# A change to a kernel

A Trainium2 kernel in Tile. Each change is traced through the code before it is run; then its result is given, and at the end why.

## The inputs

From the reference program:

~~~python
D_MODEL = 1024
BATCH = 1
SEQ = 512
DEPTH = 2
CHUNK = 64
Q_BLOCK = 128
EPS = 1e-6
MLA_HEADS = 6
MLA_Q_RANK = 256
MLA_KV_RANK = 128
MLA_NOPE = 64
MLA_ROPE = 32
MLA_V = 64
ROPE_THETA = 10000.0
DIFF_HEADS = 6
DIFF_QK = 32
DIFF_V = 2 * DIFF_QK
CH_HEADS = 4
CH_HD = 64
CH_LEFT = 8
CH_BAND = (CH_LEFT + 1) * CHUNK
REL_MAX = 256
N_REL = REL_MAX + CHUNK
MLA_WIDTH = MLA_HEADS * MLA_V
DIFF_WIDTH = DIFF_HEADS * DIFF_V
CH_WIDTH = CH_HEADS * CH_HD
MIX_WIDTH = MLA_WIDTH + DIFF_WIDTH + CH_WIDTH
IN_MLA = MLA_Q_RANK + MLA_KV_RANK + MLA_ROPE
IN_DIFF = 2 * DIFF_HEADS * 2 * DIFF_QK + DIFF_HEADS * DIFF_V
IN_CH = 3 * CH_WIDTH
IN_WIDTH = IN_MLA + IN_DIFF + IN_CH
D_FF = 2816
CONV_W = 3
DEPTH_2 = 1
N_HEADS_ATTN = 8
HEAD_DIM = 64
D_ATTN = N_HEADS_ATTN * HEAD_DIM
D_SSM = D_MODEL // 2
SSM_GROUP = 16
N_SSM_GROUPS = D_SSM // SSM_GROUP
SSM_STATE = 64
DT_MIN = 1e-3
DT_MAX = 1e-1
N_EXPERT_GROUPS = 4
EXPERTS_PER_GROUP = 8
TOP_K = 2
D_EXPERT = D_MODEL // 4
def setup_inputs(seed=0):
    out = dict(first_inputs(seed))
    for name, value in second_inputs(seed + 1).items():
        if name != "x":
            out[name + "_2"] = value
    return out
def setup_inputs(seed=0):
    import zlib
    import numpy as np
    out = dict(_drawn_inputs(seed))
    spreads = {}
    factors = {'mla_q_norm': 3.001,
     'mla_kv_norm': 2.957,
     'diff_norm': 3.172,
     'mla_out_norm': 2.887,
     'chunk_out_norm': 4.49,
     'norm_mix_g_2': 2.827,
     'q_norm_g_2': 7.855,
     'k_norm_g_2': 5.667,
     'ssm_A_re_2': 64.0,
     'ssm_B_im_2': 2.765,
     'ssm_C_re_2': 2.673,
     'b_router_group_2': 29.057,
     'b_router_expert_2': 8.0,
     'ssm_C_im_2': 2.835,
     'norm_ffn_g_2': 3.905}
    for name, (base, spread) in spreads.items():
        noise = np.random.default_rng([zlib.crc32(name.encode()), seed]).standard_normal(out[name].shape)
        drawn = base * np.exp(spread * noise) if base else spread * noise
        out[name] = __import__('jax').numpy.asarray(drawn.astype(out[name].dtype))
    for name, factor in factors.items():
        out[name] = (out[name] * factor).astype(out[name].dtype)
    return out
~~~

## The kernel

This version passes the check below. Parts that the changes do not touch are left out, as marked.

~~~python
import math
from contextlib import ExitStack
import numpy as np
import concourse.bass as bass
import concourse.tile as tile
from concourse import mybir
F32 = mybir.dt.float32
F32R = mybir.dt.float32r
BF16 = mybir.dt.bfloat16
F16 = mybir.dt.float16
I32 = mybir.dt.int32
AF = mybir.ActivationFunctionType
OP = mybir.AluOpType
AX = mybir.AxisListType
PSUM = bass.MemoryType.PSUM
DRAM = bass.MemoryType.DRAM
S = 512
D = 1024
KD = 8
EPS = 1e-6
NEG = -1e30
LAYERS = 2
MIX1 = "f4 f1 f0 f2 n1 f3 q0 f7 n3 f5 f8 n4 n0 q1 f6 f9 f10 f11 n9 a2 n7 a7 q2 a3 a5 q3 n6 a0 n10 a6 a1 a4"
MIX2 = "u0 y0 u1 u2 u3 A0 y1 y2 g0 g1 y3 p0 g2 g3 p1 A1 g4 p2 g5 A2 p3 p4 p5 A3 g6 p6 g7 p7"
NQK = 18
EARLY = (2, 3)
XPRI = 1000
FIRST = (2, 4)
ORDER = "c1 c0 M0 M1 C0 M2 d0 m C1 l0 d1 D0 l1 n d2 D1 w0 o0 w1 l2 w2 D2 w3 w4 w5 o1 w6 o2 w7"
DFF = 2816
KF = DFF // 128
QOFF = [0, 128, 384, 768]
QW = 1280
ROPE_INV = [
# ... lines 35 to 39 left out
_C = {}
_o = 0
for _n, _w in (("ident", 128), ("ones", 1), ("half", 2),
               ("inv", 1), ("sgn", 1), (None, 0),
               ("hsgn", 1), ("hneg", 1), ("iota", 64), ("npow", 16), ("dmask", 128)):
    if _n is None:
        NCST = _o
        continue
    _C[_n] = (_o, _w)
    _o += _w
NALL = _o
CAP = 96
NEX = 4
NLIST = 16
NRAW = (6, 2, 0, 1)
AHEAD = 2
CHAIN = 2
EXTRA = 29
ORDERED = (mybir.EngineType.PE, mybir.EngineType.Activation, mybir.EngineType.DVE, mybir.EngineType.Pool, mybir.EngineType.SP)
MOE = "s P4 m Q4 g0 P5 h3 Q5 g1 t a b H0 X l3 g2 L0 H1 d0 Z L1 y0 d1 H2 L2 y1 g3"
RW1 = (0, 0, 0, 0, 0, 0, 0, 0)
RW2 = (1, 1, 1, 1, 1, 1, 0, 2)
NHB = 22
RW = 100
def _constants():
    c = np.zeros((128, NALL), np.float32)
    i = np.arange(128)
    def put(name, a):
        o, w = _C[name]
        c[:, o:o + w] = a
# ... lines 70 to 86 left out
_M = {}
# ... lines 88 to 91 left out
NMC = _o
def _moe_constants():
    c = np.zeros((128, NMC), np.float32)
    i = np.arange(128)
    def put(name, a):
        o, w = _M[name]
        c[:, o:o + w] = a
# ... lines 99 to 102 left out
    put("te", np.tile(np.arange(32), NEX))
# ... lines 104 to 106 left out
def _mtiles(w, cols):
    k = w.shape[0] // 128
    n = len(cols) // 128
    a = w[:, np.asarray(cols)]
    return np.ascontiguousarray(a.reshape(k, 128, n, 128).transpose(2, 1, 0, 3)).reshape(n, 128, k * 128)
def _cols(v):
    return np.ascontiguousarray(v.reshape(-1, 128).T)
SP1 = {"attn": 0, "mq": 8, "mkv": 10, "diff": 11, "mout": 14, "cout": 17, "ffn": 19, "cw": 27, "cb": 27 + 132}
# ... lines 115 to 117 left out
def _host(inp):
# ... lines 119 to 126 left out
    wp, wu, wo1, wo2, wfi, wfo, sp, tb = [], [], [], [], [], [], [], []
# ... lines 128 to 179 left out
    a["sp2"] = np.concatenate([
        _cols(f["final_norm"]), _cols(f["norm_mix_g_2"][0]), _cols(f["norm_ffn_g_2"][0]),
        np.tile(f["q_norm_g_2"][0], 2)[:, None], np.tile(f["k_norm_g_2"][0], 2)[:, None], bf], 1)
    def two(x, y):
        return np.concatenate([x, y], 0)
# ... lines 185 to 190 left out
    a["i512"] = np.ascontiguousarray(np.broadcast_to(np.arange(512, dtype=np.float32), (128, 512)))
    wr = np.concatenate([f["w_router_group_2"][0], f["w_router_expert_2"][0]], 1)
    a["wr"] = np.ascontiguousarray(wr.reshape(KD, 128, 36).transpose(1, 0, 2)).reshape(128, KD * 36)
    a["br"] = np.concatenate([f["b_router_group_2"][0], f["b_router_expert_2"][0]]).reshape(1, 36)
    gu = np.concatenate([f["w_expert_gate_2"][0], f["w_expert_up_2"][0]], 2).reshape(32, 2, 4, 128, 512)
    dn = f["w_expert_down_2"][0].reshape(32, 1, 2, 128, 1024)
    a["we"] = np.concatenate([gu.transpose(0, 1, 3, 2, 4).reshape(32, 2, 128, 2048),
                              dn.transpose(0, 1, 3, 2, 4).reshape(32, 1, 128, 2048)], 1)
    a["ssdt"] = f["ssm_log_dt_2"].reshape(1, 32)
    a["ssd"] = f["ssm_D_2"].reshape(1, 512)
    return a
BUFS = {"vf": 1, "xs": 2, "sqa": 1, "PT": 6, "E": 4, "B": 2, "V": 2, "u": 5, "lp": 1, "sm": 8, "rs": 8, "ss": 8, "od": 1, "ofd": 2, "xh": 2, "xl": 2, "ye": 3, "raw0": NRAW[0], "raw1": NRAW[1], "raw2": NRAW[2], "raw3": NRAW[3], "mh": 7, "ml": 6, "yo": 2, "ind": 1, "xr": 4, "ud": 4, "fd": 1, "xrd": 1, "stab": 1, "sl": 7, "ix": 7, "yb": 1, "ld": 1, "Bd": 1, "hld": 16, "vd": 8, "gad": 1, "ya": 4, "gs": 8, "ga": 3, "wr": 1, "rsel": 1}
def prior(offset):
    def deco(f):
        def g(self, *a, **k):
            with self.tc.high_priority(offset=offset):
                return f(self, *a, **k)
        return g
    return deco
class K:
    def __init__(self, tc, A, out, stop=None, dbg=None):
        self.tc, self.nc, self.A, self.out = tc, tc.nc, A, out
        self.stop, self.dbg = stop, dbg
        self.n = 0
        self.turn = 0
    def T(self, pool, shape, dt, tag):
        self.n += 1
        return pool.tile(shape, dt, tag=tag, name=f"{tag}_{self.n}", bufs=BUFS.get(tag))
    def run(self):
        nc, tc = self.nc, self.tc
        with ExitStack() as c:
            e = c.enter_context
            self.cp = e(tc.tile_pool(name="cp", bufs=1))
            self.dr = e(tc.tile_pool(name="dr", bufs=2, space=DRAM))
            self.pacc = e(tc.tile_pool(name="pacc", bufs=2, space=PSUM))
            self.ps = e(tc.tile_pool(name="ps", bufs=2, space=PSUM))
            self.pt = e(tc.tile_pool(name="pt", bufs=3, space=PSUM))
            self.po = e(tc.tile_pool(name="po", bufs=1, space=PSUM))
            self.late = ExitStack()
            with ExitStack() as c2:
                e = c2.enter_context
                self.smp = e(tc.tile_pool(name="smp", bufs=6))
                self.wfp = e(tc.tile_pool(name="wfp", bufs=3))
                self.wsp = e(tc.tile_pool(name="wsp", bufs=2))
                self.xp = e(tc.tile_pool(name="xp", bufs=2))
                self.rp = e(tc.tile_pool(name="rp", bufs=1))
                self.hb = e(tc.tile_pool(name="hb", bufs=NHB))
                self.spp = e(tc.tile_pool(name="spp", bufs=2))
# ... lines 239 to 244 left out
    def psum(self, pool, tag, shape=(128, 512)):
        return self.T(pool, list(shape), F32, tag)
    def split(self, hi, lo, src, scale=None):
        nc = self.nc
        if scale is None:
            nc.scalar.activation(hi, src, AF.Copy)
            nc.vector.tensor_tensor(lo, src, hi.bitcast(F32), op=OP.subtract)
        else:
            nc.scalar.activation(hi, src, AF.Copy, scale=scale)
            nc.vector.scalar_tensor_tensor(lo, src, scale, hi.bitcast(F32), op0=OP.mult, op1=OP.subtract)
    def mm3(self, out, lh, rh, start, stop):
        mm = self.nc.tensor.matmul
        mm(out, lh[0], rh[0], start=start, stop=False)
        mm(out, lh[0], rh[1], start=False, stop=False)
        self.last_mm = mm(out, lh[1], rh[0], start=False, stop=stop).ins
    def weights(self, src, w=None):
        nc = self.nc
        n = src.shape[-1]
        if w is None:
            w = self.T(self.wfp, [128, 1024], F32, "w")[:, :n]
            nc.sync.dma_start(w, src)
        hi = self.T(self.wsp, [128, 1024], F32R, "wh")[:, :n]
        lo = self.T(self.wsp, [128, 1024], F32R, "wl")[:, :n]
        self.split(hi, lo, w)
        return hi, lo
    def proj(self, w, o, h, acc, first=True, last=True):
        n = len(h)
        for k in range(n):
            c = slice(o + 128 * k, o + 128 * k + 128)
            self.mm3(acc, (w[0][:, c], w[1][:, c]), h[k], first and k == 0, last and k == n - 1)
# ... lines 275 to 306 left out
    def tok_sums(self, sqs, rhs, n):
        pt = self.psum(self.pt, "t")
        for t in range(4):
            for i, sq in enumerate(sqs):
                self.nc.tensor.matmul(pt[:, n * t:n * t + n], sq[:, 128 * t:128 * t + 128], rhs,
                                      start=i == 0, stop=i == len(sqs) - 1)
        return pt[:, :4 * n]
    def rstd(self, sqs, width, scale=None):
        nc = self.nc
        pt = self.tok_sums(sqs, self.c("ones"), 1)
        v = self.T(self.smp, [128, 8], F32, "nv")[:, :4]
        nc.vector.tensor_scalar(v, pt, 1.0 / width, EPS, op0=OP.mult, op1=OP.add)
        y = self.newton(v, 4)
        if scale is not None:
            y2 = self.T(self.smp, [128, 8], F32, "ny")[:, :4]
            nc.vector.tensor_scalar(y2, y, scale, None, op0=OP.mult)
            y = y2
        return y
    @prior(1000)
    def bcast(self, y):
        pt = self.psum(self.pt, "t")
        for t in range(4):
            self.nc.tensor.matmul(pt[:, 128 * t:128 * t + 128], y[:, t:t + 1].to_broadcast([128, 128]),
                                  self.c("ident"), start=True, stop=True)
        return pt
    def bcast_sb(self, y, tag="R"):
        pt = self.bcast(y)
        r = self.T(self.rp, [128, 512], F32, tag)
        self.nc.scalar.copy(r, pt)
        return r
    def c(self, name):
        o, w = _C[name]
        if o >= NCST:
            return self.cst2[:, o - NCST:o - NCST + w]
        return self.cst[:, o:o + w]
    def setup(self):
        nc, A, cp = self.nc, self.A, self.cp
# ... lines 344 to 354 left out
        self.Bd = self.T(self.dr, [6, 128, QW], F32, "Bd")
    def positions(self, pf):
        nc, A = self.nc, self.A
        pi = self.T(self.xp, [128, 512], F32, "sq").bitcast(I32)
        nc.gpsimd.dma_start(pi, A["pos"].to_broadcast([128, 512]))
        nc.vector.tensor_copy(pf, pi)
        qi = self.T(self.smp, [128, 8], I32, "nyi")[:, :4]
        nc.gpsimd.dma_start(qi, A["pos"].rearrange("a (t p) -> p (a t)", p=128))
        posq = self.T(self.smp, [128, 4], F32, "posq")
        nc.vector.tensor_copy(posq, qi)
        nc.vector.tensor_scalar(posq, posq, -1.0, None, op0=OP.mult)
        return posq
    def rope_factors(self, pf, ang, kk):
        nc = self.nc
        R = slice(64, 128)
        nc.vector.tensor_scalar(ang[R], pf[R], self.c("inv")[R], None, op0=OP.mult)
        nc.vector.tensor_scalar(kk[R], ang[R], 1.0 / (2 * math.pi), 12582912.0, op0=OP.mult, op1=OP.add)
        nc.vector.tensor_scalar(kk[R], kk[R], 12582912.0, None, op0=OP.subtract)
        self.reduce_2pi(ang[R], kk[R])
        q = slice(64, 96)
        nc.scalar.activation(ang[q], ang[q], AF.Abs)
        nc.vector.tensor_scalar(ang[q], ang[q], -1.0, math.pi / 2, op0=OP.mult, op1=OP.add)
        nc.vector.tensor_scalar(ang[R], ang[R], math.pi, -math.pi, op0=OP.min, op1=OP.max)
        nc.scalar.activation(self.CS[R], ang[R], AF.Sin, scale=self.c("sgn")[R])
    def distances(self, pf, posq):
        nc = self.nc
        dist = self.T(self.ap, [128, QW], F32, "E")
        for t in range(4):
            n = 128 * (t + 1)
            nc.scalar.activation(dist[:, QOFF[t]:QOFF[t] + n], pf[:, :n], AF.Abs, bias=posq[:, t:t + 1])
            own = dist[:, QOFF[t] + n - 128:QOFF[t] + n]
            nc.vector.tensor_tensor(own, own, self.mchunk, op=OP.subtract)
        for h in range(6):
            B = self.T(self.ap, [128, QW], F32, "E")
            nc.vector.tensor_scalar(B, dist, -(2.0 ** (-8.0 * (h + 1) / 6)) * 32.0 ** 0.5, None, op0=OP.mult)
            nc.gpsimd.dma_start(self.Bd[h], B)
    def reduce_2pi(self, x, k):
        nc = self.nc
        rest = 2 * math.pi
        for bits in (2, 9, 17, None):
            if bits is None:
                p = float(np.float32(rest))
            else:
                p = math.floor(rest * 2.0 ** bits) / 2.0 ** bits
                rest -= p
            nc.vector.scalar_tensor_tensor(x, k, -p, x, op0=OP.mult, op1=OP.add)
    def x_in(self):
        nc, A = self.nc, self.A
        self.xd = [A["xT"][m] for m in range(KD)]
        self.hn = []
        xs = [self.T(self.hb, [128, 512], F32, "hb") for _ in range(KD)]
        self.sp = self.T(self.spp, [128, NSP1], F32, "sp")
        self.early = {}
        with self.tc.high_priority(offset=XPRI):
            for m, x in enumerate(xs):
                nc.sync.dma_start(x, self.xd[m])
                if m == 0:
                    nc.sync.dma_start(self.sp, A["sp"][0])
                if m in FIRST:
                    i = FIRST.index(m)
                    w = self.early[i] = self.T(self.wfp, [128, 1024], F32, "w")
                    nc.sync.dma_start(w, A["wp"][0, i])
        for m, x in enumerate(xs):
            self.h_tile(x, m, self.sp[:, SP1["attn"] + m:SP1["attn"] + m + 1], nc.gpsimd)
    def h_tile(self, x, m, gain, adder=None):
        nc = self.nc
        if m == 0:
            self.sqacc = self.T(self.xp, [128, 512], F32, "sqa")
            nc.scalar.activation(self.sqacc, x, AF.Square)
        else:
            sq = self.T(self.xp, [128, 512], F32, "sq")
            nc.scalar.activation(sq, x, AF.Square)
            (adder or nc.vector).tensor_tensor(self.sqacc, self.sqacc, sq, op=OP.add)
        hi = self.T(self.hb, [128, 512], F32R, "hb")
        lo = self.T(self.hb, [128, 512], F32R, "hb")
        self.split(hi, lo, x, scale=gain)
        self.hn.append((hi, lo))
    def x_new(self, x, m, gain, xd):
        self.nc.sync.dma_start(xd, x)
        self.h_tile(x, m, gain)
    def xdram(self):
        d = self.T(self.dr, [KD, 128, 512], F32, "xd")
        return [d[m] for m in range(KD)]
    @prior(200)
    def pv(self, E, vt, hd, u):
# ... lines 440 to 442 left out
        PT = {}
        for g in groups:
            bank = self.psum(self.pt, "t")
            w = 0
            for kt, off in g:
                for qt in range(kt, 4):
                    c = off + 128 * (qt - kt)
                    nc.tensor.transpose(bank[:, c:c + 128], E[:, QOFF[qt] + 128 * kt:QOFF[qt] + 128 * kt + 128], self.c("ident"))
                    w = max(w, c + 128)
            hi = self.T(self.ap, [128, 512], F32R, "PT")
            lo = self.T(self.ap, [128, 512], F32R, "PT")
            self.split(hi[:, :w], lo[:, :w], bank[:, :w])
            for kt, off in g:
                n = 512 - 128 * kt
                PT[kt] = (hi[:, off:off + n], lo[:, off:off + n])
        for i, kt in enumerate((0, 1, 3, 2)):
            c = slice(128 * kt, 512)
# ... lines 460 to 484 left out
    def softmax(self, score, sm, bias=None, scale=1.0, mask=None):
        nc = self.nc
        E = self.T(self.ap, [128, QW], F32, "E")
# ... lines 488 to 503 left out
    def sums(self):
        return self.T(self.smp, [128, 4, 2], F32, "sm")
    def recip(self, sm):
        r = self.T(self.smp, [128, 4, 2], F32, "rs")
        self.nc.vector.reciprocal(r, sm)
        return r
    def bcast2(self, f):
        pt = self.psum(self.pt, "t")
        for t in range(4):
            for h in range(2):
                self.nc.tensor.matmul(pt[64 * h:64 * h + 64, 128 * t:128 * t + 128], f[:, t, h:h + 1].to_broadcast([128, 64]),
                                      self.c("ident"), start=True, stop=True)
        return pt
    @prior(1000)
    def bcast2_(self, f):
        return self.bcast2(f)
    @prior(1000)
    def square_sums(self, u, r=None):
        nc = self.nc
        sq = self.T(self.xp, [128, 512], F32, "sq")
        nc.scalar.activation(sq, u, AF.Square)
        pt = self.tok_sums([sq], self.c("half"), 2).rearrange("p (t h) -> p t h", h=2)
        if r is None:
            return pt
        v = self.T(self.smp, [128, 4, 2], F32, "ss")
        nc.vector.tensor_tensor(v, pt, r, op=OP.mult)
        nc.vector.tensor_tensor(v, v, r, op=OP.mult)
        return v
    def layer(self, l):
        tc = self.tc
        with ExitStack() as c:
            e = c.enter_context
            self.ap = e(tc.tile_pool(name=f"ap{l}", bufs=4))
            self.qkp = e(tc.tile_pool(name=f"qk{l}", bufs=NQK))
            self.tfp = e(tc.tile_pool(name=f"tf{l}", bufs=5))
            self.attention(l)
        with ExitStack() as c:
            e = c.enter_context
            self.hp = e(tc.tile_pool(name=f"hid{l}", bufs=40))
            self.fp = e(tc.tile_pool(name=f"ffn{l}", bufs=3))
            self.ffn(l)
    def attention(self, l):
        nc, tc, A, sp = self.nc, self.tc, self.A, self.sp
        h = self.hn
        wsrc = A["wp"][l]
        HB = lambda dt=F32R: self.T(self.hb, [128, 512], dt, "hb")
        TF = lambda dt=F32: self.T(self.tfp, [128, 512], dt, "tf")
        UT = lambda: self.T(self.tfp, [128, 512], F32, "u")
        QK = lambda: self.T(self.qkp, [128, 512], F32R, "qk")
        y = self.rstd([self.sqacc], D)
        R = self.bcast_sb(y)
        lamt = TF()[:, :128]
        nc.gpsimd.dma_start(lamt, A["lam"][l].to_broadcast([128, 128]))
        lv = lamt.rearrange("p (a b c) -> p a b c", a=2, b=2)
        lp = self.T(self.smp, [128, 2, 32], F32, "lp")
        nc.vector.tensor_tensor(lp, lv[:, :, 0, :], lv[:, :, 1, :], op=OP.mult)
        ls = self.T(self.smp, [128, 2], F32, "ls")
        nc.vector.reduce_sum(ls, lp, axis=AX.X)
        le = self.T(self.smp, [128, 2], F32, "le")
        nc.scalar.activation(le, ls, AF.Exp)
        lam = self.T(self.smp, [128, 1], F32, "lam")
        lam_init = 0.8 - 0.6 * math.exp(-0.3 * l)
        nc.vector.tensor_tensor(lam, le[:, 0:1], le[:, 1:2], op=OP.subtract)
        nc.vector.tensor_scalar(lam, lam, lam_init, None, op0=OP.add)
        def gain(name, i):
            return sp[:, SP1[name] + i:SP1[name] + i + 1]
        def mtile(i):
            w = self.weights(wsrc[i], self.early.pop(i, None))
            acc = self.psum(self.ps, "s") if i in EARLY else self.psum(self.pacc, "acc")
            self.proj(w, 0, h, acc)
            return acc
        def latent(ids, name, width, scale=None):
            hl, sqs = [], []
            for j, i in enumerate(ids):
                acc = mtile(i)
                raw = TF()
                nc.vector.tensor_tensor(raw, acc, R, op=OP.mult)
                sq = self.T(self.xp, [128, 512], F32, "sq")
                nc.scalar.activation(sq, raw, AF.Square)
                sqs.append(sq)
                a, b = QK(), QK()
                self.split(a, b, raw, scale=gain(name, j))
                hl.append((a, b))
            return hl, self.rstd(sqs, width, scale)
        def spill(i):
            acc = mtile(i)
            t = TF()
            nc.vector.tensor_tensor(t, acc, R, op=OP.mult)
            hl = TF(F32R), TF(F32R)
            self.split(hl[0], hl[1], t)
            d = self.T(self.dr, [2, 128, 512], F32, "hld")
            for j in range(2):
                nc.sync.dma_start(d[j], hl[j].bitcast(F32))
            return d
        def spill_v(i):
            acc = mtile(i)
            t = TF()
            nc.vector.tensor_tensor(t, acc, R, op=OP.mult)
            d = self.T(self.dr, [128, 512], F32, "vd")
            nc.sync.dma_start(d, t)
            return d
        def spill3(i):
            return spill(i), spill(i + 1), spill_v(i + 2)
        def values(d):
            vf = self.T(self.tfp, [128, 512], F32, "vf")
            nc.sync.dma_start(vf, d)
            return self.vtile(vf)
        def norm_out(us, rs, sq, name):
            v = sq[0]
            for x in sq[1:]:
# ... lines 614 to 633 left out
        RQ = self.T(self.rp, [128, 512], F32, "RQ")
# ... lines 635 to 639 left out
        U = slice(64, 128)
# ... lines 641 to 649 left out
        def mla(p):
# ... lines 651 to 672 left out
            for hd in range(2):
                def score(qt, out, last, q=qs[hd], k=ks[hd]):
                    c = slice(128 * qt, 128 * qt + 128)
                    n = 128 * (qt + 1)
                    nc.tensor.matmul(out, q[0][:, c], k[0][:, :n], start=True, stop=False)
                    nc.tensor.matmul(out, q[0][:, c], k[1][:, :n], start=False, stop=False)
                    nc.tensor.matmul(out, q[1][:, c], k[0][:, :n], start=False, stop=last)
                E = self.softmax(score, sm[:, :, hd], mask=self.mchunk)
# ... lines 681 to 683 left out
        def chunk(p, src):
# ... lines 685 to 687 left out
            for hd in range(2):
# ... lines 689 to 695 left out
                TB = self.T(self.ap, [128, QW], F32, "B")[:, :512]
                nc.sync.dma_start(TB, A["tb"][l, 2 * p + hd])
                nc.scalar.activation(TB, TB, AF.Copy, scale=8.0)
                nc.vector.tensor_tensor(TB[:, 384:], TB[:, 384:], self.mchunk, op=OP.add)
                def score(qt, out, last, q=q, k0=k0, k1=k1):
                    c = slice(128 * qt, 128 * qt + 128)
                    n = 128 * (qt + 1)
                    nc.tensor.matmul(out, q[:, c], k0[:, :n], start=True, stop=False)
                    nc.tensor.matmul(out, q[:, c], k1[:, :n], start=False, stop=last)
                E = self.softmax(score, sm[:, :, hd], bias=lambda qt, n: TB[:, 384 - 128 * qt:512], scale=0.125)
# ... lines 706 to 709 left out
        def diff_in(src):
            stacks = []
            for s in range(2):
                tiles = []
                for i in range(4):
                    t = QK()
                    for g in range(4):
                        part = g // 2 if s == 0 else g % 2
                        nc.sync.dma_start(t[32 * g:32 * g + 32].bitcast(F32), src[s][part, 32 * i:32 * i + 32, :])
                    tiles.append(t)
                stacks.append(tiles)
            return stacks, values(src[2])
        def diff(p, src):
            stacks, vt = src
            u, sm = UT(), self.sums()
            for hd in range(2):
                B = self.T(self.ap, [128, QW], F32, "B")
# ... lines 727 to 729 left out
                for m in range(2):
                    def score(qt, out, last, q=stacks[0][2 * hd + m], k=stacks[1][2 * hd + m]):
                        nc.tensor.matmul(out, q[:, 128 * qt:128 * qt + 128], k[:, :128 * (qt + 1)], start=True, stop=last)
                    es.append(self.softmax(score, sm[:, :, hd] if m == 0 else sm1, bias=lambda qt, n: B[:, QOFF[qt]:QOFF[qt] + n],
# ... lines 734 to 741 left out
            return u, sm
        def diff_out(p, u, sm):
            r = self.recip(sm)
            ss = self.square_sums(u, r)
            v = self.T(self.smp, [128, 8], F32, "nv")
            nc.vector.tensor_scalar(v, ss.rearrange("p t h -> p (t h)"), 1.0 / 64, EPS, op0=OP.mult, op1=OP.add)
            yy = self.newton(v, 8).rearrange("p (t h) -> p t h", h=2)
            nc.vector.scalar_tensor_tensor(r, yy, lam_init - 1.0, r, op0=OP.mult, op1=OP.mult)
            nc.vector.scalar_tensor_tensor(u, u, gain("diff", p), self.bcast2_(r), op0=OP.mult, op1=OP.mult)
            hl = HB(), HB()
            self.split(hl[0], hl[1], u)
            o2.append(hl)
        xold = self.xd
        self.xd = self.xdram()
        xa = []
        def first_part(ms):
            for m in ms:
                w = self.weights(A["wo1"][l, m])
                acc = self.psum(self.pacc, "acc")
                self.proj(w, 0, o1, acc)
                xo = self.T(self.xp, [128, 512], F32, "xs")
                nc.sync.dma_start(xo, xold[m])
                x = HB(F32)
                nc.vector.tensor_tensor(x, acc, xo, op=OP.add)
                xa.append(x)
# ... lines 767 to 794 left out
        self.hn = []
# ... lines 796 to 803 left out
    def ffn(self, l):
        nc, A, sp = self.nc, self.A, self.sp
        h = self.hn
        R = self.bcast_sb(self.rstd([self.sqacc], D))
# ... lines 808 to 832 left out
        last = l == LAYERS - 1
        self.sp = self.T(self.spp, [128, NSP1], F32, "sp")
# ... lines 835 to 840 left out
        self.hn = []
        xold = self.xd
        self.xd = self.xdram()
# ... lines 844 to 856 left out
    def last_x(self, xn, m):
        nc = self.nc
        sp = self.sp
        gf = sp[:, SP2["fin"] + m:SP2["fin"] + m + 1]
        if m == 0:
            self.sqacc2 = self.T(self.rp, [128, 512], F32, "Rkv")
            nc.scalar.activation(self.sqacc2, xn, AF.Square, scale=gf)
        else:
            sq = self.T(self.xp, [128, 512], F32, "sq")
            nc.scalar.activation(sq, xn, AF.Square, scale=gf)
            nc.vector.tensor_tensor(self.sqacc2, self.sqacc2, sq, op=OP.add)
        self.x_new(xn, m, sp[:, NSP2 + m:NSP2 + m + 1], self.xd[m])
    def mixer(self):
        nc, tc, A = self.nc, self.tc, self.A
        sp = self.sp
# ... lines 872 to 882 left out
        R = self.bcast_sb(y12)
        h = self.hn
        def mtile(i, spare=True):
            w = self.weights(A["wz"][i])
            self.turn += 1
            acc = self.psum(self.po, "o") if spare and self.turn % 3 == 0 else self.psum(self.pacc, "acc")
            self.proj(w, 0, h, acc)
            return acc
        def small(w, k, hh):
            acc = self.psum(self.pacc, "acc")
            self.proj(w, 0, hh, acc)
            return acc
        def gate(i, spare, d=None):
            acc = mtile(i, spare)
            t = self.T(self.gsp, [128, 512], F32, "gs") if d is None else self.T(self.tfp, [128, 512], F32, "tf")
            nc.vector.tensor_tensor(t, acc, R, op=OP.mult)
            nc.scalar.activation(t, t, AF.Sigmoid)
            if d is None:
                return t
            nc.sync.dma_start(d, t)
        gad = self.T(self.dr, [KD, 128, 512], F32, "gad")
        gs, spilled = [], {}
        yu = []
        with ExitStack() as c:
            e = c.enter_context
            with ExitStack() as c1:
                e1 = c1.enter_context
                self.sq_ = e1(tc.tile_pool(name="ssm", bufs=1))
                self.tfp = e1(tc.tile_pool(name="tf2", bufs=6))
# ... lines 912 to 924 left out
            with ExitStack() as c3:
                e3 = c3.enter_context
                self.gsp = e3(tc.tile_pool(name="gsp", bufs=8))
                self.sy = e3(tc.tile_pool(name="ssy", bufs=8))
                SY = lambda: self.T(self.sy, [128, 512], F32R, "sy")
                def parts(x):
                    hl = SY(), SY()
                    self.split(hl[0], hl[1], x)
                    return hl
                with ExitStack() as c1:
                    e1 = c1.enter_context
                    self.ap = e1(tc.tile_pool(name="ap2", bufs=3))
                    self.qkp = e1(tc.tile_pool(name="qk2", bufs=9))
                    self.tfp = e1(tc.tile_pool(name="tf3", bufs=2))
# ... lines 939 to 964 left out
                late = lambda n, bufs: self.late.enter_context(tc.tile_pool(name=n, bufs=bufs, side="right"))
# ... lines 966 to 968 left out
                gp = e3(tc.tile_pool(name="gp", bufs=3))
# ... lines 970 to 983 left out
            self.rt = self.rts.enter_context(tc.tile_pool(name="rt", bufs=1, side="right"))
            self.xrp = e(tc.tile_pool(name="xrp", bufs=4))
# ... lines 986 to 1002 left out
            L = self.logits = self.T(self.rt, [128, 4, 36], F32, "L")
# ... lines 1004 to 1009 left out
    def moe_in(self):
        nc, A, M = self.nc, self.A, self.rt
# ... lines 1012 to 1015 left out
        wr = self.T(self.xp, [128, 512], F32, "xs")[:, :KD * 36]
        nc.sync.dma_start(wr, A["wr"])
        wr = wr.rearrange("p (k c) -> p k c", k=KD)
        self.wr = self.T(self.xrp, [128, KD, RW], F32R, "wr")
# ... lines 1020 to 1022 left out
        self.rsel = self.T(self.xrp, [128, 36], F32, "rsel")[:RW]
# ... lines 1024 to 1026 left out
        self.xrd = self.T(self.dr, [S, D], F32, "xrd")
        self.stab = self.T(self.dr, [2 * S + 128, 4], F32, "stab")
# ... lines 1029 to 1035 left out
        on = self.T(M, [128, 32 * NEX], F32, "on")
# ... lines 1037 to 1044 left out
        for t in range(4):
            nc.vector.memset(self.vals[:, :, t, 7:8], 128.0 * t)
    def x_out(self, x, m, gain, racc):
        nc = self.nc
        self.hn = []
# ... lines 1050 to 1060 left out
        nc.scalar.activation(g, x, AF.Copy, scale=gain)
# ... lines 1062 to 1081 left out
        nc.scalar.activation(ang, ang, AF.Sin, scale=sin_scale)
        return k, ang
    def ssm(self, mtile, R):
        nc, A, P = self.nc, self.A, self.sq_
        TT = nc.vector.tensor_tensor
        Q = lambda tag, shape=(128, 512): self.T(P, list(shape), F32, tag)
# ... lines 1088 to 1097 left out
        are, aim = sa[:, 0:32], sa[:, 32:64]
        ard, al = Q("ard", (128, 32)), Q("al", (128, 32))
        TT(ard, are, dt, op=OP.mult)
        TT(al, aim, dt, op=OP.mult)
        k = Q("k32", (128, 32))
        def turns(x):
            nc.vector.tensor_scalar(k, x, 1.0 / (2 * math.pi), 12582912.0, op0=OP.mult, op1=OP.add)
            nc.vector.tensor_scalar(k, k, 12582912.0, None, op0=OP.subtract)
            self.reduce_2pi(x, k)
        def halves(x, name):
            hi = self.T(P, [128, 32], F32R, name + "h")
            lo = Q(name + "l", (128, 32))
            nc.scalar.activation(hi, x, AF.Copy)
            TT(lo, x, hi.bitcast(F32), op=OP.subtract)
            return hi.bitcast(F32), lo
# ... lines 1113 to 1130 left out
        TT(den, are, are, op=OP.mult)
# ... lines 1132 to 1137 left out
        TT(q1, br, are, op=OP.mult)
# ... lines 1139 to 1141 left out
        TT(q2, bi, are, op=OP.mult)
# ... lines 1143 to 1158 left out
        def quarter(i):
            gq = slice(8 * i, 8 * i + 8)
            U = Q("U", (128, 8, 64))
# ... lines 1162 to 1174 left out
            def W4(x):
                return x.unsqueeze(3).to_broadcast([128, 8, 8, 16])
            def C4(x):
                return x.unsqueeze(2).to_broadcast([128, 8, 8, 16])
# ... lines 1179 to 1192 left out
            E = Q("Eg", (128, 8, 192))
# ... lines 1194 to 1203 left out
            M = Q("M", (128, 128))
            TT(M, dm[:, 128 * i:128 * i + 128], self.c("dmask"), op=OP.mult)
            TT(M, bank[:, :128], M, op=OP.add)
            KT = Q("KT", (128, 8, 128))
# ... lines 1208 to 1210 left out
            J = lambda x: x[:, gq].unsqueeze(2).to_broadcast([128, 8, 64])
# ... lines 1212 to 1215 left out
            CT, SS = self.sin_cos(P, an, kk, lo, None, self.c("hsgn"))
# ... lines 1217 to 1228 left out
            Z = Q("lo", (128, 8, 64))
# ... lines 1230 to 1234 left out
            Y = Q("ET", (64, 8, 8, 16))
# ... lines 1236 to 1252 left out
    def forget_gate(self, acc, R):
# ... lines 1254 to 1258 left out
        nc.vector.tensor_tensor(f, f, R[r], op=OP.mult)
        nc.vector.tensor_scalar(f, f, self.sp[r, SP2["bf"]:SP2["bf"] + 1], None, op0=OP.add)
        nc.scalar.activation(g, f, AF.Abs)
        nc.scalar.activation(g, g, AF.Exp, scale=-1.0)
# ... lines 1263 to 1265 left out
        F = self.T(P, [8, 512], F32, "lo")
        nc.vector.tensor_tensor_scan(F, g, f, 0.0, op0=OP.mult, op1=OP.add)
        nc.vector.tensor_scalar(F, F, -8.0, None, op0=OP.mult)
        self.fd = self.T(self.dr, [8, 512], F32, "fd")
        nc.sync.dma_start(self.fd, F)
    def forget_spill(self, mtile, R, p, j):
        nc, sp = self.nc, self.sp
        TF = lambda dt=F32: self.T(self.tfp, [128, 512], dt, "tf")
        acc = mtile(13 + 3 * p + j)
        t = TF()
        nc.vector.tensor_tensor(t, acc, R, op=OP.mult)
# ... lines 1277 to 1285 left out
    def forget_norm(self, t, yy, j):
        nc, sp = self.nc, self.sp
        TF = lambda dt=F32: self.T(self.tfp, [128, 512], dt, "tf")
        pt = self.bcast2(yy)
        gn = SP2[("qg", "kg")[j]]
        nc.vector.scalar_tensor_tensor(t, t, sp[:, gn:gn + 1], pt, op0=OP.mult, op1=OP.mult)
        hl = TF(F32R), TF(F32R)
        self.split(hl[0], hl[1], t)
        d = self.T(self.dr, [2, 128, 512], F32, "hld")
        for i in range(2):
            nc.sync.dma_start(d[i], hl[i].bitcast(F32))
        return d
    def forget(self, p, src):
        nc = self.nc
        QK = lambda: self.T(self.qkp, [128, 512], F32R, "qk")
        dq, dk, dv = src
        vf = self.T(self.tfp, [128, 512], F32, "vf")
        nc.sync.dma_start(vf, dv)
        vt = self.vtile(vf)
        u, sm = self.T(self.tfp, [128, 512], F32, "ya"), self.sums()
        for hd in range(2):
            rows = slice(64 * hd, 64 * hd + 64)
            q, k0, k1 = QK(), QK(), QK()
            for g in range(2):
                gr = slice(64 * g, 64 * g + 64)
                nc.sync.dma_start(q[gr].bitcast(F32), dq[g, rows, :])
                nc.sync.dma_start(k0[gr].bitcast(F32), dk[0, rows, :])
                nc.sync.dma_start(k1[gr].bitcast(F32), dk[1, rows, :])
            B = self.T(self.tfp, [128, 512], F32, "tf")
            nc.sync.dma_start(B, self.fd[2 * p + hd:2 * p + hd + 1, :].to_broadcast([128, 512]))
            def score(qt, out, last, q=q, k0=k0, k1=k1):
                c = slice(128 * qt, 128 * qt + 128)
                n = 128 * (qt + 1)
                nc.tensor.matmul(out, q[:, c], k0[:, :n], start=True, stop=False)
                nc.tensor.matmul(out, q[:, c], k1[:, :n], start=False, stop=last)
            E = self.softmax(score, sm[:, :, hd], bias=lambda qt, n, B=B: B[:, :n], scale=0.125, mask=self.mcausal)
            self.pv(E, vt, hd, u)
        nc.vector.tensor_tensor(u, u, self.bcast2(self.recip(sm)), op=OP.mult)
        return u
    def mc(self, name):
        o, w = _M[name]
        return self.mcst[:, o:o + w]
    def moe(self):
        nc, tc, A = self.nc, self.tc, self.A
        with ExitStack() as c:
            e = c.enter_context
            self.mx = e(tc.tile_pool(name="mx", bufs=2))
            self.mw = e(tc.tile_pool(name="mw", bufs=4))
            P = e(tc.tile_pool(name="moe", bufs=1))
            self.XT = self.T(P, [128, KD, S * 2 + 128], F32, "XT")
            nc.gpsimd.memset(self.XT[:, :, S * 2:], 0.0)
            self.mrw.append(self.mw)
            self.route(P)
            self.rts.close()
            self.mrw.append(self.late.enter_context(tc.tile_pool(name="mrw3", bufs=NRAW[3], side="right")))
            recs = {}
            def job(i):
                for j in range(i, min(i + AHEAD, 32)):
                    if j not in recs:
                        recs[j] = self.records(self.offs[0:1, j:j + 1] if j else None, CAP)
                return Expert(self, i, A["we"][i], recs[i], self.big[:CAP, i:i + 1], self.offs[0:1, i:i + 1] if i else None, CAP)
            prev, mark = None, None
            seq = list(range(32))
            seq.insert(EXTRA, 32)
            extra = []
            def start(n):
                if n >= len(seq):
                    return None
                i = seq[n]
                if i == EXTRA - 6:
                    extra.extend(self.dynamic(0))
                return Expert(self, 32, *extra) if i == 32 else job(i)
            x = start(0)
            x.run("x h0 l0 z h1 l1 h2 l2")
            for n in range(len(seq)):
                nxt = start(n + 1)
                if n == CHAIN:
                    mark = len(nc.cur_bb.bb.instructions)
                for what in MOE.split():
                    k, j = what[0], int(what[1:] or 0)
                    if k in "PQ":
                        y, k = prev, "hl"["PQ".index(k)]
                    elif k in "hlgx":
                        y = x
                    elif k in "HLXZ":
                        y = nxt
                    else:
                        y = prev
                    if y is not None:
                        y.step(k.lower(), j)
                prev, x = x, nxt
# ... lines 1377 to 1381 left out
    def in_order(self, mark):
        last = {}
        for i in self.nc.cur_bb.bb.instructions[mark:]:
            if i.engine in last and i.engine in ORDERED:
                self.tc.add_manual_dep(i, last[i.engine].name, mybir.DependencyInfo(mybir.DependencyClass.NoSync, mybir.DependencyReason.DATA),
                                       reason="order")
            last[i.engine] = i
    def dynamic(self, i):
        nc = self.nc
        at = lambda r: self.lists[0:1, bass.ds(i + r * NLIST, 1)] if r or not isinstance(i, int) else self.lists[0:1, 0:1]
        ev = nc.sync.value_load(at(0), min_val=0, max_val=31)
        we = self.A["we"][bass.ds(ev, 1)].rearrange("a c p f -> (a c) p f")
        rem = self.T(self.mx, [128, 1], F32, "rem")
        nc.sync.dma_start(rem, self.ld[2:3, bass.ds(i, 1)].to_broadcast([128, 1]))
        big = self.T(self.mx, [128, 1], F32, "bigx")
        nc.vector.tensor_scalar(big, self.pn, rem, float(1 << 20), op0=OP.is_ge, op1=OP.mult)
        return we, self.records(at(1), 128), big, at(1)
    def records(self, off, n):
        nc = self.nc
        sl = self.T(self.mx, [128, 4], F32, "sl")[:n]
        if off is None:
            src = self.stab[0:n]
        else:
            src = self.stab[bass.ds(nc.sync.value_load(off, min_val=0, max_val=2 * S), n), :]
        nc.sync.dma_start(sl, src)
        return sl
    def first_max(self, x, m, n, iota):
        nc, P = self.nc, self.rt
        mx = self.T(P, [128, m, 1], F32, f"fm{m}")
        nc.vector.tensor_reduce(mx, x, axis=AX.X, op=OP.max)
        eq = self.T(P, [128, m, n], F32, f"fe{n}")
        nc.vector.tensor_tensor(eq, x, mx.to_broadcast([128, m, n]), op=OP.is_equal)
# ... lines 1414 to 1416 left out
        nc.vector.tensor_reduce(mn, eq, axis=AX.X, op=OP.min)
# ... lines 1418 to 1420 left out
    def route(self, M):
        nc, tc, A, P = self.nc, self.tc, self.A, self.rt
        TT = nc.vector.tensor_tensor
        R3, L = self.R3, self.logits
        ltri, ones, on = self.route_const
# ... lines 1426 to 1429 left out
        nc.vector.tensor_reduce(em, el, axis=AX.X, op=OP.max)
# ... lines 1431 to 1434 left out
        nc.vector.tensor_reduce(gm, gl, axis=AX.X, op=OP.max)
# ... lines 1436 to 1441 left out
        nc.vector.tensor_reduce(gsum, eg, axis=AX.X, op=OP.add)
# ... lines 1443 to 1445 left out
        OH = self.T(P, [128, 2, 4, 32], F32, "OH")
# ... lines 1447 to 1457 left out
        nc.vector.tensor_reduce(ms, sel, axis=AX.X, op=OP.add)
# ... lines 1459 to 1482 left out
        off = self.T(P, [128, 32], F32, "off")
        nc.vector.tensor_tensor_scan(off, on[:, 0:32], cnt, 0.0, op0=OP.mult, op1=OP.add)
        TT(off, off, cnt, op=OP.subtract)
        self.pn = self.T(M, [128, 1], F32, "pn")
        nc.vector.tensor_copy(self.pn, self.mc("pn")[:, 0:1])
        big = self.big = self.T(M, [128, 32], F32, "big")
# ... lines 1489 to 1522 left out
        for c in range(8):
# ... lines 1524 to 1527 left out
            for b in range(2):
# ... lines 1529 to 1531 left out
                nc.scalar.copy(self.XT[:, 4 * b:4 * b + 4, 128 * c:128 * c + 128], bank.rearrange("p (k c) -> p k c", k=4))
        self.offs = self.T(M, [1, 32], I32, "offs")
        nc.vector.tensor_copy(self.offs, off[0:1])
        B = lambda x: x.unsqueeze(1).to_broadcast([128, NEX, 32])
        V = lambda x: x.rearrange("p (j e) -> p j e", j=NEX)
# ... lines 1537 to 1541 left out
        nc.vector.tensor_tensor_scan(inc, on, fl, 0.0, op0=OP.mult, op1=OP.add)
# ... lines 1543 to 1545 left out
        start = self.T(P, [128, 32 * NEX], F32, "start")
        TT(V(start), V(self.mc("tc")), B(off), op=OP.add)
        rem = self.T(P, [128, 32 * NEX], F32, "remt")
        nc.vector.scalar_tensor_tensor(V(rem), V(self.mc("tc")), -1.0, B(cnt), op0=OP.mult, op1=OP.add)
        for i, x in enumerate((self.mc("te"), start, rem)):
            TT(fl, cs, x, op=OP.mult)
            nc.vector.reduce_sum(ej[:, i:i + 1], fl, axis=AX.X)
        self.nx = self.T(M, [128, 1], I32, "nx")
        nc.vector.tensor_copy(self.nx, inc[:, 32 * NEX - 1:32 * NEX])
        self.ld = self.T(self.dr, [3, NLIST], F32, "ld")
        nc.sync.dma_start(self.ld.rearrange("a b -> b a"), ej[0:NLIST, 0:3])
        lf = self.T(P, [1, 3 * NLIST], F32, "lf")
        nc.sync.dma_start(lf, self.ld.rearrange("a b -> (a b)").unsqueeze(0))
        self.lists = self.T(M, [1, 3 * NLIST], I32, "lists")
        nc.vector.tensor_copy(self.lists, lf)
    def ready_raw(self):
        i = self.raws
        self.ready.setdefault(i // 3, []).append(self.expert_raw(self.A["we"][i // 3, i % 3]))
    def expert_raw(self, src):
        r = self.raws % sum(NRAW)
        i = next(j for j in range(len(NRAW)) if r < sum(NRAW[:j + 1]))
        pool, tag = self.mrw[i], f"raw{i}"
        self.raws += 1
        w = self.T(pool, [128, 2048], F32, tag)
        self.nc.sync.dma_start(w, src)
        return w
class Expert:
    def __init__(self, K, i, we, sl, big, off, n=128):
        self.K, self.i, self.sl, self.big, self.off, self.n = K, i, sl, big, off, n
        raws = K.ready.pop(i, [])
        self.raw = raws + [K.expert_raw(we[j]) for j in range(len(raws), 3)]
        self.W = {}
    def run(self, steps):
        for w in steps.split():
            self.step(w[0], int(w[1:] or 0))
    def step(self, k, j):
        K, nc, n, sl = self.K, self.K.nc, self.n, self.sl
        if k == "h":
            w = self.raw[j // 2][:, 1024 * (j % 2):1024 * (j % 2) + 1024]
            hi, lo = K.T(K.mw, [128, 1024], F32R, "mh"), K.T(K.mw, [128, 1024], F32R, "ml")
            self.W[j] = hi, lo, w
            nc.scalar.activation(hi, w, AF.Copy)
        elif k == "l":
            hi, lo, w = self.W[j]
            with K.tc.issue_after(K.routed) if self.i < 2 else ExitStack():
                nc.vector.tensor_tensor(lo, w, hi.bitcast(F32), op=OP.subtract)
        elif k == "x":
            self.x = tuple(K.T(K.mx, [128, KD, n], F32R, t) for t in ("xh", "xl"))
            nc.scalar.activation(self.x[0], self.cols(nc.scalar), AF.Copy)
        elif k == "z":
            nc.vector.tensor_tensor(self.x[1], self.cols(nc.vector), self.x[0].bitcast(F32), op=OP.subtract)
        elif k == "g":
# ... lines 1598 to 1600 left out
            for i in (2 * j, 2 * j + 1):
                d = slice(512 * (i % 2), 512 * (i % 2) + 512)
                K.mm3(self.acc, (x[0][:, i], x[1][:, i]), (w[0][:, d], w[1][:, d]), i == 0, i == 7)
        elif k == "s":
            self.a = K.T(K.mx, [128, 256], F32, "a")[:n]
            nc.scalar.activation(self.a, self.acc[:, 0:256], AF.Silu, scale=sl[:, 2:3])
        elif k == "m":
            nc.vector.scalar_tensor_tensor(self.a, self.a, sl[:, 1:2], self.acc[:, 256:512], op0=OP.mult, op1=OP.mult)
            self.ix = K.T(K.mx, [128, 1], I32, "ix")[:n]
            nc.vector.tensor_tensor(self.ix, sl[:, 0:1], self.big, op=OP.add)
        elif k == "t":
            self.bank = K.psum(K.pt, "t")[:, 0:2 * n]
            for i in range(2):
                nc.tensor.transpose(self.bank[:, n * i:n * i + n], self.a[:, 128 * i:128 * i + 128], K.c("ident")[:n, :n])
        elif k == "a":
            self.h = tuple(K.T(K.mx, [128, 256], F32R, x)[:, :2 * n] for x in ("ah", "al"))
            nc.scalar.activation(self.h[0], self.bank, AF.Copy)
        elif k == "b":
            nc.vector.tensor_tensor(self.h[1], self.bank, self.h[0].bitcast(F32), op=OP.subtract)
        elif k == "d":
            self.o = K.psum(K.ps, "s")[:n]
            for i in range(2):
                c, d = slice(n * i, n * i + n), slice(512 * j, 512 * j + 512)
                w = self.W[4 + i]
                K.mm3(self.o, (self.h[0][:, c], self.h[1][:, c]), (w[0][:, d], w[1][:, d]), i == 0, i == 1)
        elif k == "y":
            if j == 0:
                self.y = K.T(*((K.mrw[3], [128, D], F32, "yo") if self.i % 2 else (K.mx, [128, D], F32, "ye")))[:n]
            nc.scalar.copy(self.y[:, 512 * j:512 * j + 512], self.o)
            if j == 1:
                nc.gpsimd.indirect_dma_start(out=K.out, out_offset=bass.IndirectOffsetOnAxis(ap=self.ix, axis=0), in_=self.y,
                                             in_offset=None, bounds_check=S - 1, oob_is_err=False, compute_op=OP.add)
    def cols(self, eng):
        K, n = self.K, self.n
        return K.XT[:, :, 0:n] if self.off is None else K.XT[:, :, bass.ds(eng.value_load(self.off, min_val=0, max_val=2 * S), n)]
def kernel(**inputs):
    import concourse.bacc as bacc
    from concourse.bass_utils import run_bass_kernel_spmd
    nc = bacc.Bacc("TRN2", target_bir_lowering=False, num_devices=1)
    arrays, aps = {}, {}
    for name, a in _host(inputs).items():
        a = np.ascontiguousarray(a)
        arrays[f"in_{name}"] = a
        aps[name] = nc.dram_tensor(f"in_{name}", a.shape, mybir.dt.from_np(a.dtype), kind="ExternalInput").ap()
    out = nc.dram_tensor("out_0", (S, D), F32, kind="ExternalOutput").ap()
# ... lines 1646 to 1650 left out
~~~

## The check

Each version is built for the chip and then run in the instruction-level simulator with its race detector on. The run must end, and the outputs must be finite and agree with the reference within bounds. A version can fail by a data race, a semaphore race, a deadlock, NaN or inf, wrong values, a read of memory that it has not written, or a refusal by the build. The simulator fills memory that was never written with NaN and refuses most reads of bytes that still belong to an earlier tile. Tile gives a tile its slot at its first write; tiles of one tag take their slots in the order in which the code first writes them, while other ready work may be reordered; a deadlock over slots is found when the kernel is built.

## Change 1, to the kernel above

~~~diff
--- before.py
+++ after.py
@@ -51,10 +51,11 @@
 CAP = 96
 NEX = 4
 NLIST = 16
-NRAW = (6, 2, 0, 1)
+NRAW = (6, 2, 0, 2)
 AHEAD = 2
 CHAIN = 2
 EXTRA = 29
+EORD = [0, 1, 8, 16, 24] + [8 * g + j - (g > 0) for j in range(2, 9) for g in range(4) if g or j < 8]
 ORDERED = (mybir.EngineType.PE, mybir.EngineType.Activation, mybir.EngineType.DVE, mybir.EngineType.Pool, mybir.EngineType.SP)
 MOE = "s P4 m Q4 g0 P5 h3 Q5 g1 t a b H0 X l3 g2 L0 H1 d0 Z L1 y0 d1 H2 L2 y1 g3"
 RW1 = (0, 0, 0, 0, 0, 0, 0, 0)
@@ -199,7 +200,7 @@
     a["ssdt"] = f["ssm_log_dt_2"].reshape(1, 32)
     a["ssd"] = f["ssm_D_2"].reshape(1, 512)
     return a
-BUFS = {"vf": 1, "xs": 2, "sqa": 1, "PT": 6, "E": 4, "B": 2, "V": 2, "u": 5, "lp": 1, "sm": 8, "rs": 8, "ss": 8, "od": 1, "ofd": 2, "xh": 2, "xl": 2, "ye": 3, "raw0": NRAW[0], "raw1": NRAW[1], "raw2": NRAW[2], "raw3": NRAW[3], "mh": 7, "ml": 6, "yo": 2, "ind": 1, "xr": 4, "ud": 4, "fd": 1, "xrd": 1, "stab": 1, "sl": 7, "ix": 7, "yb": 1, "ld": 1, "Bd": 1, "hld": 16, "vd": 8, "gad": 1, "ya": 4, "gs": 8, "ga": 3, "wr": 1, "rsel": 1}
+BUFS = {"vf": 1, "xs": 2, "sqa": 1, "PT": 6, "E": 4, "B": 2, "V": 2, "u": 5, "lp": 1, "sm": 8, "rs": 8, "ss": 8, "od": 1, "ofd": 2, "xh": 2, "xl": 2, "ye": 3, "raw0": NRAW[0], "raw1": NRAW[1], "raw2": NRAW[2], "raw3": NRAW[3], "mh": 7, "ml": 6, "ind": 1, "xr": 4, "ud": 4, "fd": 1, "xrd": 1, "stab": 1, "sl": 7, "ix": 7, "yb": 1, "ld": 1, "Bd": 1, "hld": 16, "vd": 8, "gad": 1, "ya": 4, "gs": 8, "ga": 3, "wr": 1, "rsel": 1}
 def prior(offset):
     def deco(f):
         def g(self, *a, **k):
@@ -1339,11 +1340,14 @@
             self.rts.close()
             self.mrw.append(self.late.enter_context(tc.tile_pool(name="mrw3", bufs=NRAW[3], side="right")))
             recs = {}
+            self.outs = {}
+            off = lambda i: self.offs[0:1, EORD[i]:EORD[i] + 1] if i else None
             def job(i):
                 for j in range(i, min(i + AHEAD, 32)):
                     if j not in recs:
-                        recs[j] = self.records(self.offs[0:1, j:j + 1] if j else None, CAP)
-                return Expert(self, i, A["we"][i], recs[i], self.big[:CAP, i:i + 1], self.offs[0:1, i:i + 1] if i else None, CAP)
+                        recs[j] = self.records(off(j), CAP)
+                e = EORD[i]
+                return Expert(self, i, A["we"][e], recs[i], self.big[:CAP, e:e + 1], off(i), CAP, e // 8)
             prev, mark = None, None
             seq = list(range(32))
             seq.insert(EXTRA, 32)
@@ -1560,7 +1564,7 @@
         nc.vector.tensor_copy(self.lists, lf)
     def ready_raw(self):
         i = self.raws
-        self.ready.setdefault(i // 3, []).append(self.expert_raw(self.A["we"][i // 3, i % 3]))
+        self.ready.setdefault(i // 3, []).append(self.expert_raw(self.A["we"][EORD[i // 3], i % 3]))
     def expert_raw(self, src):
         r = self.raws % sum(NRAW)
         i = next(j for j in range(len(NRAW)) if r < sum(NRAW[:j + 1]))
@@ -1570,8 +1574,8 @@
         self.nc.sync.dma_start(w, src)
         return w
 class Expert:
-    def __init__(self, K, i, we, sl, big, off, n=128):
-        self.K, self.i, self.sl, self.big, self.off, self.n = K, i, sl, big, off, n
+    def __init__(self, K, i, we, sl, big, off, n=128, group=None):
+        self.K, self.i, self.sl, self.big, self.off, self.n, self.group = K, i, sl, big, off, n, group
         raws = K.ready.pop(i, [])
         self.raw = raws + [K.expert_raw(we[j]) for j in range(len(raws), 3)]
         self.W = {}
@@ -1625,11 +1629,24 @@
                 K.mm3(self.o, (self.h[0][:, c], self.h[1][:, c]), (w[0][:, d], w[1][:, d]), i == 0, i == 1)
         elif k == "y":
             if j == 0:
-                self.y = K.T(*((K.mrw[3], [128, D], F32, "yo") if self.i % 2 else (K.mx, [128, D], F32, "ye")))[:n]
+                self.y = K.T(K.mx, [128, D], F32, "ye")[:n]
             nc.scalar.copy(self.y[:, 512 * j:512 * j + 512], self.o)
             if j == 1:
-                nc.gpsimd.indirect_dma_start(out=K.out, out_offset=bass.IndirectOffsetOnAxis(ap=self.ix, axis=0), in_=self.y,
-                                             in_offset=None, bounds_check=S - 1, oob_is_err=False, compute_op=OP.add)
+                d = nc.gpsimd.indirect_dma_start(out=K.out, out_offset=bass.IndirectOffsetOnAxis(ap=self.ix, axis=0), in_=self.y,
+                                                 in_offset=None, bounds_check=S - 1, oob_is_err=False, compute_op=OP.add)
+                if self.i <= 32:
+                    self.in_group(d.ins)
+    def in_group(self, d):
+        tc, last = self.K.tc, self.K.outs
+        after = list(last.values()) if self.group is None or self.i == 31 else [last[self.group]] if self.group in last else list(last.values())[:1]
+        if last:
+            tc.declare_no_dep(d, group="out", reason="rows of other tokens")
+            d2 = {x.name: x for x in after}
+            for x in d2.values():
+                tc.add_manual_dep(d, x.name, mybir.DependencyInfo(mybir.DependencyClass.Sync, mybir.DependencyReason.DATA), reason="rows of the same tokens")
+        tc.add_to_no_dep_group("out", d)
+        for g in range(4) if self.group is None else (self.group,):
+            last[g] = d
     def cols(self, eng):
         K, n = self.K, self.n
         return K.XT[:, :, 0:n] if self.off is None else K.XT[:, :, bass.ds(eng.value_load(self.off, min_val=0, max_val=2 * S), n)]
~~~

### Trace

1. The hunks, in order.
- `NRAW` goes from `(6, 2, 0, 1)` to `(6, 2, 0, 2)`: tag `raw3` and pool `mrw3` get 2 slots; the rotation modulus goes from 9 to 10.
- `EORD` is new: a map from job position to expert number.
- `BUFS` loses `"yo": 2`.
- `moe`: new `self.outs`, new `off(i)`; `job` indexes `we`, `big`, `offs` by `EORD[i]` and passes group `e // 8`.
- `ready_raw` loads `we[EORD[i // 3], i % 3]`.
- `Expert.__init__` gains `group`.
- Step `y`: every `self.y` comes from tag `ye` (3 slots); the accumulating scatter into `K.out` is passed to `in_group`, which removes and adds dependencies on DRAM `out`.

2. Is `EORD` a permutation of 0..31? The head is 0, 1, 8, 16, 24. For j=2: 2, 9, 17, 25. For j=5: 5, 12, 20, 28. For j=7: 7, 14, 22, 30. For j=8, g=0 is dropped: 15, 23, 31. The count is 5 + 24 + 3 = 32. Group 0 gets 0..7; group 1 gets 8 and 9..15; groups 2 and 3 likewise. Each expert appears once. Groups by position: 0, 0, 1, 2, 3, 0, 1, 2, 3, ..., positions 25..28 are 0, 1, 2, 3, and positions 29, 30, 31 are 1, 2, 3.

3. Do weights, records and masks stay matched? `off(0)` is None and `EORD[0]` is 0, whose offset is 0 since `off` is the scan minus `cnt`. `recs[j]` is keyed by position and read as `recs[i]`. For i=2, e=8: `we[8]`, `big[:CAP, 8:9]`, `offs[0:1, 8:9]`, all inside 32 columns. `K.ready.pop(i, [])` is keyed by position, and `ready_raw` fills key `i // 3` from `EORD[i // 3]`, so both agree. The extra job passes `we` from `dynamic`, untouched. `issue_after` for `self.i < 2` still covers experts 0 and 1.

4. Space. Removed from `mrw3`: `yo`, 2 × 1024 × 4 = 8192 bytes per partition. Added: one `raw3` slot, 2048 × 4 = 8192 bytes. `ye` stays at 3. The sum is unchanged.

5. Raw rotation. With modulus 10, r 0..5 goes to `raw0`, 6..7 to `raw1`, 8..9 to `raw3`. `mrw[3]` is appended before `start(0)`; the first r=8 was `raw3` before too, so early `ready_raw` calls reach it no sooner. Each tag is reused after 10 loads against 9, which loosens the slot waits.

6. Can `ye` with 3 slots deadlock? Job n writes its tile at `y0`, `y1`, and the slot of the job three places back is freed when that scatter ends. waits Every manual edge points to an instruction written earlier, so no cycle forms. A stall is the worst result.

7. The scatter order is as in `seq`: positions 0..28, then 32 (inserted at `EXTRA` = 29), then 29, 30, 31. Running `in_group`:
- d0: `last` is empty, so its dependencies are kept; it joins group "out"; `last[0]=d0`.
- d1: after d0.
- d2 (group 1): not in `last`, so `list(last.values())[:1]` gives d1. d3 and d4 also get d1, the first dict entry.
- d5 (group 0): after d1. d6: after d2. d7: after d3.
- d32 (group None): after d25..d28, then all four entries become d32.
- d29, d30: after d32. d31: `self.i == 31`, after d32, d29, d30, d32, with duplicates removed by `d2`.
Every scatter chains back to d0, which keeps its order behind the earlier writers of `out`. Every scatter also precedes d31, so later work that orders behind d31 is behind all of them. The lines after the loop (1377 to 1381) are left out.

8. Which pairs are left unordered? The manual edges of d2, d3, d4, d5 all name d1 only. In the middle, d14 and d15 sit on different chains. All are accumulating writes into `K.out`. The Trainium skill, page "DMA: Bandwidth & Descriptors", states that an accumulating DMA reads its destination and writes it later with nothing holding the bytes, so another write landing in between is lost, and that DMAs sharing a queue are not ordered. The `in_order` edges are `NoSync`, issue order only. So these pairs are safe only if their rows are disjoint.

9. Are the rows disjoint? The reference has `N_EXPERT_GROUPS = 4`, `EXPERTS_PER_GROUP = 8`, `TOP_K = 2`, and the printed routing takes a group maximum (`gm`) and a one-hot `OH` of shape [128, 2, 4, 32]: two choices over 32 experts per token. `big` and `offs` use the same 32 numbering as `we`. The lines that confine both choices to one group of 8 are left out of `route`; the printed names fit that scheme and nothing printed contradicts it. On that footing a token's two experts share `e // 8`, lie on one chain, and are ordered by Sync edges: for experts 8 and 9, d6 waits on d2.

10. Padding rows. A job reads 96 records from its offset, so records beyond its count belong to the next experts, possibly of another group: expert 7's tail runs into expert 8's tokens. `self.ix = sl[:, 0:1] + self.big`, and in `dynamic` the mask is `is_ge` times `1 << 20`. Such indices exceed `bounds_check=S - 1` (511) and `oob_is_err=False` is set. The line filling `self.big` is left out. Accumulating those rows would double-count tokens, so the mask is needed for the values already; the new need is that a dropped row makes no access at all. On out-of-bounds rows of an indirect DMA the Trainium skill does not say.

11. The overflow job. Its expert is chosen at run time, so its group is unknown. Step 7 shows it waits on all four chains and the later jobs come behind it, which covers any expert. Jobs with `self.i > 32` skip `in_group` and keep the automatic dependencies.

12. Builder calls. `declare_no_dep` comes before `add_manual_dep`, so the Sync edges are assumed to survive the removal. `add_manual_dep` has the argument form used in `in_order`. Up to four DMA waits fall on d32; of a limit the Trainium skill does not say. The SBUF reads of `ix` and `y` are not against members of group "out", so those edges remain.

13. Weighing. No fault certain on every schedule was found. The riskiest new access is the pair of unordered scatter-adds into `K.out` from different groups, such as d2 and d3. It is closed by row disjointness: `e // 8` picks the chain, and `self.big` with `bounds_check` drops foreign rows. The remaining risks, in rank: a race report on `out` if masked rows or whole-tensor extents count as accesses, then a build refusal of the no-dep calls. A pass is forecast.

Verdict before the run: it passes the check (chance of passing: 77 in 100).

### Result

The version failed with a data race.

~~~text
RaceCondition: Single-core race (core 0)
READ(out_0) without proper synchronization with prior op WRITE(out_0) that updates DMASW2_49 to 48, but this READ only waited on DMASW2_49 >= 32. Both are SDMA packets (numbered per (queue, engine) ring, over the whole run, in the order their producers registered them): prior is packet #18 on SWDGE queue 0 (qPoolDynamic) engine 1; current is packet #19 on SWDGE queue 0 (qPoolDynamic) engine 0: different SDMA engines of one queue, and nothing but a waited semaphore orders packets across engines. Remedy: wait the earlier DMA's semaphore before issuing the later one, or keep every packet of one d [cut]
Prior Instruction I-16570 :  PL DMACopy wait:S[Activation_49]>=1216 out=[dt.float32@out_0_set:[[1024, 512], [1, 1024]]] in=[dt.float32@ye_3760_16554_set:[[1024, 96], [1, 1024]], dt.int32@ix_3744_16480_set:[[1, 96], [1, 1]], R[Pool_val_511_16568]] queue=qPoolDynamic mode=Copy oob_is_err=False cce_op=AluOpType.add single_packet=False ant_dge_precooked=False  update:S[DMASW2_49]+=16
Current Instruction I-16690 :  PL DMACopy wait:S[Activation_49]>=1227 out=[dt.float32@out_0_set:[[1024, 512], [1, 1024]]] in=[dt.float32@ye_3787_16674_set:[[1024, 96], [1, 1024]], dt.int32@ix_3771_16600_set:[[1, 96], [1, 1]], R[Pool_val_511_16688]] queue=qPoolDynamic mode=Copy oob_is_err=False cce_op=AluOpType.add single_packet=False ant_dge_precooked=False  update:S[DMASW3_49]+=16
~~~

## Why change 1 failed

Another version passed the same check. Against the failing version (the hunks that bear on the fault; 6 others are left out):

~~~diff
--- before.py
+++ after.py
@@ -51,11 +50,10 @@
 CAP = 96
 NEX = 4
 NLIST = 16
-NRAW = (6, 2, 0, 2)
+NRAW = (6, 2, 0, 1)
 AHEAD = 2
 CHAIN = 2
 EXTRA = 29
-EORD = [0, 1, 8, 16, 24] + [8 * g + j - (g > 0) for j in range(2, 9) for g in range(4) if g or j < 8]
 ORDERED = (mybir.EngineType.PE, mybir.EngineType.Activation, mybir.EngineType.DVE, mybir.EngineType.Pool, mybir.EngineType.SP)
 MOE = "s P4 m Q4 g0 P5 h3 Q5 g1 t a b H0 X l3 g2 L0 H1 d0 Z L1 y0 d1 H2 L2 y1 g3"
 RW1 = (0, 0, 0, 0, 0, 0, 0, 0)
@@ -1340,14 +1353,11 @@
             self.rts.close()
             self.mrw.append(self.late.enter_context(tc.tile_pool(name="mrw3", bufs=NRAW[3], side="right")))
             recs = {}
-            self.outs = {}
-            off = lambda i: self.offs[0:1, EORD[i]:EORD[i] + 1] if i else None
             def job(i):
                 for j in range(i, min(i + AHEAD, 32)):
                     if j not in recs:
-                        recs[j] = self.records(off(j), CAP)
-                e = EORD[i]
-                return Expert(self, i, A["we"][e], recs[i], self.big[:CAP, e:e + 1], off(i), CAP, e // 8)
+                        recs[j] = self.records(self.offs[0:1, j:j + 1] if j else None, CAP)
+                return Expert(self, i, A["we"][i], recs[i], self.big[:CAP, i:i + 1], self.offs[0:1, i:i + 1] if i else None, CAP)
             prev, mark = None, None
             seq = list(range(32))
             seq.insert(EXTRA, 32)
@@ -1574,8 +1584,8 @@
         self.nc.sync.dma_start(w, src)
         return w
 class Expert:
-    def __init__(self, K, i, we, sl, big, off, n=128, group=None):
-        self.K, self.i, self.sl, self.big, self.off, self.n, self.group = K, i, sl, big, off, n, group
+    def __init__(self, K, i, we, sl, big, off, n=128):
+        self.K, self.i, self.sl, self.big, self.off, self.n = K, i, sl, big, off, n
         raws = K.ready.pop(i, [])
         self.raw = raws + [K.expert_raw(we[j]) for j in range(len(raws), 3)]
         self.W = {}
@@ -1629,24 +1639,11 @@
                 K.mm3(self.o, (self.h[0][:, c], self.h[1][:, c]), (w[0][:, d], w[1][:, d]), i == 0, i == 1)
         elif k == "y":
             if j == 0:
-                self.y = K.T(K.mx, [128, D], F32, "ye")[:n]
+                self.y = K.T(*((K.mrw[3], [128, D], F32, "yo") if self.i % 2 else (K.mx, [128, D], F32, "ye")))[:n]
             nc.scalar.copy(self.y[:, 512 * j:512 * j + 512], self.o)
             if j == 1:
-                d = nc.gpsimd.indirect_dma_start(out=K.out, out_offset=bass.IndirectOffsetOnAxis(ap=self.ix, axis=0), in_=self.y,
-                                                 in_offset=None, bounds_check=S - 1, oob_is_err=False, compute_op=OP.add)
-                if self.i <= 32:
-                    self.in_group(d.ins)
-    def in_group(self, d):
-        tc, last = self.K.tc, self.K.outs
-        after = list(last.values()) if self.group is None or self.i == 31 else [last[self.group]] if self.group in last else list(last.values())[:1]
-        if last:
-            tc.declare_no_dep(d, group="out", reason="rows of other tokens")
-            d2 = {x.name: x for x in after}
-            for x in d2.values():
-                tc.add_manual_dep(d, x.name, mybir.DependencyInfo(mybir.DependencyClass.Sync, mybir.DependencyReason.DATA), reason="rows of the same tokens")
-        tc.add_to_no_dep_group("out", d)
-        for g in range(4) if self.group is None else (self.group,):
-            last[g] = d
+                nc.gpsimd.indirect_dma_start(out=K.out, out_offset=bass.IndirectOffsetOnAxis(ap=self.ix, axis=0), in_=self.y,
+                                             in_offset=None, bounds_check=S - 1, oob_is_err=False, compute_op=OP.add)
     def cols(self, eng):
         K, n = self.K, self.n
         return K.XT[:, :, 0:n] if self.off is None else K.XT[:, :, bass.ds(eng.value_load(self.off, min_val=0, max_val=2 * S), n)]
~~~

Both instructions are the accumulating scatter of step `y` into `K.out`. They belong to consecutive jobs: both move 96 rows, and their Activation waits, 1216 and 1227, differ by the 11 ScalarE instructions of one job. `tc.declare_no_dep(d, group="out", ...)` removes Tile's ordering between scatters, and the Sync edges that `in_group` adds did not restore it for this pair. So I-16690 was issued with only `DMASW2_49 >= 32` known, one increment of 16 short of the 48 that marks I-16570 complete. The message does not name the pair. The counts do: 18 GpSimd DMAs come before the first scatter (2 in `positions`, 6 in `distances`, 2 for `lam`, 8 gathers), so the third DMA on `DMASW2_49` is d0 and the next, on `DMASW3_49`, is d1: positions 0 and 1 (experts 0 and 1), both of group 0, for which step 7 lists an edge.

The deciding rule is in the message: only a waited semaphore orders packets across engines. The Trainium skill, page "DMA: Bandwidth & Descriptors", agrees, and adds that a write to the same bytes that lands between an accumulate's read and its write is lost.

The same scatter stands in the passing kernel, where Tile's automatic dependency on `out` protected it. The passing version deletes `in_group`, which restores that wait: a cure, not a silencing.

Harm on a chip is unsettled. It needs a shared row, the message prints both destinations as all 512 rows without naming one, and the routing lines are left out.

The trace in hindsight. The reported pair, d0 and d1, is not among the unordered pairs that step 8 named, of which it wrote: "safe only if their rows are disjoint". Step 9 closed this "On that footing", after admitting that the confining lines were not printed; their absence is no fault, but a pass could not rest on them. Step 10 ended on "the Trainium skill does not say", and step 13 still wrote "It is closed by row disjointness". The forecast also needed the detector to judge an indirect scatter by the rows actually hit, which nothing printed shows. The printed call passes `out=K.out` whole, with `compute_op=OP.add` and run-time indices, and step 13 ranked a data race on `out` only as a residual risk. Step 12 took for granted that manual edges survive `declare_no_dep` because of call order, and steps 7 and 9 rested on those edges; I-16690 is d1, issued without the wait for d0 that its edge asked for, so that edge did not survive. The counts in steps 2, 4, 5 and 7 hold on recount. No second fault was named.

To carry over. When a change declares away the dependency between accumulating indirect DMAs into one DRAM tensor, list the neighbouring pairs left without a completion wait. Treat each as a race unless printed lines prove the rows disjoint and the detector is known to judge by those rows.
